# Closing experts of the mixture-of-experts stage: order of weight loads, PE steps and the split of the last down-projection load

A Trainium2 kernel in raw Bass, reviewed for correctness before it was run.

## The reference

~~~python
import math
import jax, jax.numpy as jnp
from jax import lax
import numpy as np
D_MODEL = 1024
BATCH = 1
SEQ = 256
DEPTH = 1
HEAD_DIM = 64
N_HEADS_SB = 8
N_HEADS_MOBA = 8
D_SB = N_HEADS_SB * HEAD_DIM
D_MOBA = N_HEADS_MOBA * HEAD_DIM
SB_Q_BLOCK = 128
MOBA_BLOCK = 256
MOBA_TOPK = 3
MOBA_Q_CHUNK = 16
REL_BUCKETS = 32
REL_MAX_DIST = 128
N_EXPERTS = 32
TOP_K = 4
D_EXPERT = D_MODEL
SWIGLU_LIMIT = 7.0
SWIGLU_ALPHA = 1.702
RMS_EPS = 1e-6
IN_SPLIT_POINTS = (D_SB, 2 * D_SB, 3 * D_SB, 3 * D_SB + D_MOBA, 3 * D_SB + 2 * D_MOBA, 3 * D_SB + 3 * D_MOBA, 3 * D_SB + 3 * D_MOBA + D_MODEL)
D_IN_PROJ = 3 * D_SB + 3 * D_MOBA + 2 * D_MODEL
kernel_name = "hybrid_stickbreak_moba_moe_block"
def rmsnorm(x, g):
    xf = x.astype(jnp.float32)
    var = jnp.mean(xf * xf, axis=-1, keepdims=True)
    return (xf * lax.rsqrt(var + RMS_EPS)).astype(x.dtype) * g
def split_heads(t, n_heads):
    B, S, _ = t.shape
    return t.reshape(B, S, n_heads, HEAD_DIM).transpose(0, 2, 1, 3)
def merge_heads(t):
    B, H, S, dh = t.shape
    return t.transpose(0, 2, 1, 3).reshape(B, S, H * dh)
def rel_bucket(dist):
    n = jnp.maximum(dist, 0)
    max_exact = REL_BUCKETS // 2
    nf = jnp.maximum(n, 1).astype(jnp.float32)
    large = max_exact + (jnp.log(nf / max_exact) / math.log(REL_MAX_DIST / max_exact)
                         * (REL_BUCKETS - max_exact)).astype(jnp.int32)
    large = jnp.minimum(large, REL_BUCKETS - 1)
    return jnp.where(n < max_exact, n, large)
def stick_breaking_attention(q, k, v):
    B, H, S, dh = q.shape
    nq = S // SB_Q_BLOCK
    qb = q.reshape(B, H, nq, SB_Q_BLOCK, dh).transpose(2, 0, 1, 3, 4)
    key_pos = jnp.arange(S)
    scale = 1.0 / math.sqrt(dh)
    def block(args):
        i, qi = args
        q_pos = i * SB_Q_BLOCK + jnp.arange(SB_Q_BLOCK)
        z = jnp.einsum('bhqd,bhkd->bhqk', qi, k).astype(jnp.float32) * scale
        causal = key_pos[None, :] < q_pos[:, None]
        log_keep = jnp.where(causal, -jax.nn.softplus(z), 0.0)
        tail = lax.cumsum(log_keep, axis=3, reverse=True) - log_keep
        a = jnp.where(causal, jnp.exp(jax.nn.log_sigmoid(z) + tail), 0.0)
        return jnp.einsum('bhqk,bhkd->bhqd', a.astype(v.dtype), v)
    out = lax.map(block, (jnp.arange(nq), qb))
    return out.transpose(1, 2, 0, 3, 4).reshape(B, H, S, dh)
_gather_blocks = jax.vmap(jax.vmap(lambda blk, idx: blk[idx]))
def moba_attention(q, k, v, rel_bias):
    B, H, S, dh = q.shape
    L = MOBA_BLOCK
    n_blk = -(-S // L)
    pad = n_blk * L - S
    kp = jnp.pad(k, ((0, 0), (0, 0), (0, pad), (0, 0)))
    vp = jnp.pad(v, ((0, 0), (0, 0), (0, pad), (0, 0)))
    k_blocks = kp.reshape(B, H, n_blk, L, dh)
    v_blocks = vp.reshape(B, H, n_blk, L, dh)
    k_mean = jnp.mean(k_blocks.astype(jnp.float32), axis=3)
    k_sel = min(MOBA_TOPK, n_blk)
    scale = 1.0 / math.sqrt(dh)
    C = MOBA_Q_CHUNK
    nq = S // C
    qc = q.reshape(B, H, nq, C, dh).transpose(2, 0, 1, 3, 4)
    offs = jnp.arange(L)
    rel_t = rel_bias.T
    head_idx = jnp.arange(H)[:, None, None, None]
    def chunk(args):
        i, qi = args
        q_pos = i * C + jnp.arange(C)
        own_blk = (i * C) // L
        gs = jnp.einsum('bhqd,bhnd->bhqn', qi.astype(jnp.float32), k_mean)
        past = jnp.arange(n_blk) < own_blk
        gs = jnp.where(past[None, None, None, :], gs, -jnp.inf)
        _, top = lax.top_k(gs, k_sel)
        sel_valid = top < own_blk
        kg = _gather_blocks(k_blocks, top)
        vg = _gather_blocks(v_blocks, top)
        s_past = jnp.einsum('bhqd,bhqmld->bhqml', qi, kg).astype(jnp.float32) * scale
        dist_past = q_pos[None, None, :, None, None] - (top[..., None] * L + offs)
        bias_past = rel_t[head_idx, rel_bucket(dist_past)]
        s_past = jnp.where(sel_valid[..., None], s_past + bias_past, -jnp.inf)
        k_own = lax.dynamic_slice_in_dim(k_blocks, own_blk, 1, axis=2)[:, :, 0]
        v_own = lax.dynamic_slice_in_dim(v_blocks, own_blk, 1, axis=2)[:, :, 0]
        s_own = jnp.einsum('bhqd,bhld->bhql', qi, k_own).astype(jnp.float32) * scale
        dist_own = q_pos[:, None] - (own_blk * L + offs)[None, :]
        bias_own = rel_t[:, rel_bucket(dist_own)]
        s_own = jnp.where((dist_own >= 0)[None, None], s_own + bias_own[None], -jnp.inf)
        scores = jnp.concatenate([s_past.reshape(B, H, C, k_sel * L), s_own], axis=-1)
        p = jax.nn.softmax(scores, axis=-1).astype(v.dtype)
        p_past = p[..., :k_sel * L].reshape(B, H, C, k_sel, L)
        p_own = p[..., k_sel * L:]
        return (jnp.einsum('bhqml,bhqmld->bhqd', p_past, vg)
                + jnp.einsum('bhql,bhld->bhqd', p_own, v_own))
    out = lax.map(chunk, (jnp.arange(nq), qc))
    return out.transpose(1, 2, 0, 3, 4).reshape(B, H, S, dh)
def moe_ffn(x, w_router, b_router, w_gate_up, b_gate_up, w_down, b_down):
    B, S, D = x.shape
    xt = x.reshape(B * S, D)
    logits = (xt @ w_router + b_router).astype(jnp.float32)
    top_val, top_idx = lax.top_k(logits, TOP_K)
    top_w = jax.nn.softmax(top_val, axis=-1)
    gates = jnp.sum(jax.nn.one_hot(top_idx, N_EXPERTS, dtype=jnp.float32) * top_w[..., None], axis=1)
    def expert_step(acc, params):
        wgu, bgu, wd, bd, g = params
        hgu = xt @ wgu + bgu
        gate = jnp.minimum(hgu[:, :D_EXPERT], SWIGLU_LIMIT)
        up = jnp.clip(hgu[:, D_EXPERT:], -SWIGLU_LIMIT, SWIGLU_LIMIT)
        y = ((up + 1.0) * (gate * jax.nn.sigmoid(SWIGLU_ALPHA * gate))) @ wd + bd
        return acc + g[:, None].astype(y.dtype) * y, None
    acc, _ = lax.scan(expert_step, jnp.zeros_like(xt), (w_gate_up, b_gate_up, w_down, b_down, gates.T))
    return acc.reshape(B, S, D)
def setup_inputs(seed: int = 0) -> dict:
    key = jax.random.key(seed)
    ks = jax.random.split(key, 15)
    f32 = jnp.float32
    nrm = lambda k, shape, s: jax.random.normal(k, shape, f32) * s
    return {
        "x": nrm(ks[0], (BATCH, SEQ, D_MODEL), 1.0),
        "norm_mix_g": 1.0 + nrm(ks[1], (DEPTH, D_MODEL), 0.02),
        "w_in": nrm(ks[2], (DEPTH, D_MODEL, D_IN_PROJ), D_MODEL ** -0.5),
        "w_proj_sb": nrm(ks[3], (DEPTH, D_SB, D_MODEL), D_SB ** -0.5),
        "w_proj_moba": nrm(ks[4], (DEPTH, D_MOBA, D_MODEL), D_MOBA ** -0.5),
        "w_out": nrm(ks[5], (DEPTH, D_MODEL, D_MODEL), D_MODEL ** -0.5),
        "rel_bias": nrm(ks[6], (REL_BUCKETS, N_HEADS_MOBA), 0.5),
        "norm_ffn_g": 1.0 + nrm(ks[7], (DEPTH, D_MODEL), 0.02),
        "w_router": nrm(ks[8], (DEPTH, D_MODEL, N_EXPERTS), D_MODEL ** -0.5),
        "b_router": nrm(ks[9], (DEPTH, N_EXPERTS), 0.01),
        "w_gate_up": nrm(ks[10], (DEPTH, N_EXPERTS, D_MODEL, 2 * D_EXPERT), D_MODEL ** -0.5),
        "b_gate_up": nrm(ks[11], (DEPTH, N_EXPERTS, 2 * D_EXPERT), 0.02),
        "w_down": nrm(ks[12], (DEPTH, N_EXPERTS, D_EXPERT, D_MODEL), D_EXPERT ** -0.5),
        "b_down": nrm(ks[13], (DEPTH, N_EXPERTS, D_MODEL), 0.02),
        "norm_final_g": 1.0 + nrm(ks[14], (D_MODEL,), 0.02),
    }
def reference(x, norm_mix_g, w_in, w_proj_sb, w_proj_moba, w_out, rel_bias, norm_ffn_g,
              w_router, b_router, w_gate_up, b_gate_up, w_down, b_down, norm_final_g):
    h = x
    for l in range(DEPTH):
        xn = rmsnorm(h, norm_mix_g[l])
        proj = xn @ w_in[l]
        q_sb, k_sb, v_sb, q_mb, k_mb, v_mb, g_sb, g_mb = jnp.split(proj, IN_SPLIT_POINTS, axis=-1)
        y_sb = stick_breaking_attention(split_heads(q_sb, N_HEADS_SB), split_heads(k_sb, N_HEADS_SB),
                                        split_heads(v_sb, N_HEADS_SB))
        y_mb = moba_attention(split_heads(q_mb, N_HEADS_MOBA), split_heads(k_mb, N_HEADS_MOBA),
                              split_heads(v_mb, N_HEADS_MOBA), rel_bias)
        merged = (jax.nn.sigmoid(g_sb) * (merge_heads(y_sb) @ w_proj_sb[l])
                  + jax.nn.sigmoid(g_mb) * (merge_heads(y_mb) @ w_proj_moba[l]))
        h = h + merged @ w_out[l]
        hn = rmsnorm(h, norm_ffn_g[l])
        h = h + moe_ffn(hn, w_router[l], b_router[l], w_gate_up[l], b_gate_up[l], w_down[l], b_down[l])
    return rmsnorm(h, norm_final_g)
_drawn_inputs = setup_inputs
def setup_inputs(seed=0):
    import zlib
    import numpy as np
    out = dict(_drawn_inputs(seed))
    spreads = {}
    factors = {'b_gate_up': 5.383, 'b_down': 6.134, 'norm_final_g': 2.876}
    for name, (base, spread) in spreads.items():
        noise = np.random.default_rng([zlib.crc32(name.encode()), seed]).standard_normal(out[name].shape)
        drawn = base * np.exp(spread * noise) if base else spread * noise
        out[name] = __import__('jax').numpy.asarray(drawn.astype(out[name].dtype))
    for name, factor in factors.items():
        out[name] = (out[name] * factor).astype(out[name].dtype)
    return out
~~~

## The kernel before

This version passed the check below.

Parts that the change does not touch are left out, as marked.

~~~python
from contextlib import ExitStack
import numpy as np
import concourse.bass as bass
from concourse import mybir
ALU = mybir.AluOpType
ACT = mybir.ActivationFunctionType
F32 = mybir.dt.float32
BF16 = mybir.dt.bfloat16
I32 = mybir.dt.int32
U32 = mybir.dt.uint32
AX_X = mybir.AxisListType.X
P = 128
HEAD_DIM = 64
REL_MAX_DIST = 128
TOP_K = 4
SWIGLU_LIMIT = 7.0
SWIGLU_ALPHA = 1.702
RMS_EPS = 1e-6
MASKED = -1.0e30
SLOTS = 64
def bucket_rows(buckets, width):
    dist = np.arange(width) - (P - 1)
# ... lines 23 to 29 left out
def hybrid_layer(nc, x, norm_mix_g, w_in, w_proj_sb, w_proj_moba, w_out, rel_bias, norm_ffn_g,
                 w_router, b_router, w_gate_up, b_gate_up, w_down, b_down, norm_final_g,
                 bucket_onehot, out):
    D = x.shape[2]
    T = x.shape[1]
    NT = T // P
    KD = D // P
    HSB = w_proj_sb.shape[1] // HEAD_DIM
    HMB = w_proj_moba.shape[1] // HEAD_DIM
    NH = HSB + HMB
    HALF = D // 2
    E = w_router.shape[2]
    BUCKETS = rel_bias.shape[0]
    UW = bucket_onehot.shape[1]
    SCALE = HEAD_DIM ** -0.5
    GU = 4
    DN = 2
    DN0 = 2 * GU
    RING = DN0 + DN
    SLOT = 4 * D
    AHEAD = 7
    TURN = 6
    MIXED = 3
    CH = 512
    NCH = w_in.shape[2] // CH
    TRI = 3 * P
    assert NT == 2 and KD == 8 and HSB == 8 and HMB == 8 and NCH == 10 and E == 32 and CH == HALF
    Q_SB, K_SB, V_SB, Q_MB, K_MB, V_MB = range(6)
# ... lines 58 to 69 left out
    NU = len(units)
    PLACE = dict(enumerate((0, 1, 2, 3, 6, 8, 9, 0, 1, 2)))
    LAST_UNIT = {c: max(n for n, u in enumerate(units) if u[1] == c) for c in range(NCH)}
    ctx = ExitStack()
    with ctx:
        def sb(name, shape, dt=F32):
            return ctx.enter_context(nc.sbuf_tensor(name, shape, dt))
        def sem(name):
            return ctx.enter_context(nc.semaphore(name))
        bank = [ctx.enter_context(nc.psum_tensor(f"bank{i}", [P, 512], F32)) for i in range(8)]
        z_bank = [bank[2], bank[3], bank[4], bank[7]]
        o_bank = [bank[5], bank[6]]
        PAIRS = NH // 2
        SB_PAIRS = HSB // 2
        ring = sb("ring", [P, RING, SLOT])
        resid = sb("resid", [P, NT, D])
        values = ring[:, 4, 0:NT * D].rearrange("p (t d) -> p t d", t=NT)
        bias = ring[:, 4, NT * D:SLOT].rearrange("p (h n) -> p h n", h=HMB)
        yT = ring[:, 5, 0:NH // 2 * T].rearrange("p (k n) -> p k n", n=T)
        att_s, att_w = (ring[:, 5, NH // 2 * T + 2 * TRI * i:NH // 2 * T + 2 * TRI * (i + 1)]
                        .rearrange("p (b n) -> p b n", b=2) for i in range(2))
        att_a, att_e = (ring[:, 7, KD * T + 2 * TRI * i:KD * T + 2 * TRI * (i + 1)]
                        .rearrange("p (b n) -> p b n", b=2) for i in range(2))
        colsT = ring[:, 7, 0:KD * T].rearrange("p (k n) -> p k n", k=KD)
        qkT = sb("qkT", [P, 16, T])
        gates = sb("gates", [P, NT, 2 * D])
# ... lines 96 to 121 left out
        gate_w = sb("gate_w", [P, NT, E])
        pick = sb("pick", [P, NT, E])
        rank = sb("rank", [P, NT, E])
        share = sb("share", [P, NT, E])
        top = sb("top", [P, NT, 8])
        cnt_i = sb("cnt_i", [P, 1], I32)
        cnt_f = sb("cnt_f", [P, 1])
        rrow = sb("rrow", [P, T])
        gslot = sb("gslot", [P, KD // 4, 4])
        pieces = [qkT[:, 4 * i:4 * i + 4, :].bitcast(BF16).rearrange("p a b -> p (a b)")
                  .rearrange("p (t d) -> p t d", t=NT) for i in range(3)]
        gatesT = gates[:, :, :].rearrange("p t d -> p (t d)").rearrange("p (g n) -> p g n", n=T)
        gate_t = gates[:, 0, 0:CH]
        sig_t = gates[:, 0, CH:2 * CH]
        up_t = gates[:, 0, 2 * CH:3 * CH]
        h_t = gates[:, 0, 3 * CH:4 * CH]
        y_t = gates[:, 1, 0:CH]
        y_last = gates[:, 1, 3 * CH:4 * CH]
        xeT = gates[:, 1, CH:2 * CH].rearrange("p (k s) -> p k s", k=KD)
        down_one = [resid[:, :, :].rearrange("p t d -> p (t d)"), extra[:, :]]
        xeT_one = y_last.rearrange("p (k s) -> p k s", k=KD)
        hT = gates[:, 1, 2 * CH:3 * CH].rearrange("p (c s) -> p c s", c=4)
        gateT = rrow[0:E, :]
        hot_sb = att_w[0:BUCKETS, 0, :]
        u_sb = att_e[0:HMB, 0, :]
        bdown_sb = qkT[0:E, 12:16, :].rearrange("p a b -> p (a b)")
        hT_last = gate_t.rearrange("p (c s) -> p c s", c=4)
        res2 = [qkT[:, 12:16, :].rearrange("p a b -> p (a b)"), gates[:, 0, 0:D]]
        trash = [t.rearrange("p t n -> p (t n)").bitcast(BF16) for t in
                 (onehot_w[:, :, :], onehot_g[:, :, :], scatter_w[:, :, :])] + [rrow[:, :].bitcast(BF16)]
        gfin = ring[:, 2, 0:D]
        hT_raw = gates[:, 1, :].rearrange("p (k n) -> p k n", k=KD)
        rawT = qkT[:, 8:16, :]
        diag = [att_s[:, t, 0:P] for t in range(NT)]
        u_dram = nc.dram_tensor("u_scratch", (HMB, UW), F32, kind="Internal").ap()
        def chunk_w(c):
            u = PLACE[c]
            return ring[:, u, :].rearrange("p (k n) -> p k n", k=KD)
        def flat(u0, u1):
            return ring[:, u0:u1, :].rearrange("p a b -> p (a b)")
        wp_sb = flat(3, 4).rearrange("p (k n) -> p k n", k=4)
        wp_mb = flat(6, 7).rearrange("p (k n) -> p k n", k=4)
        wo_sb = flat(8, 10).rearrange("p (k n) -> p k n", k=KD)
        x_in = sem("x_in")
        x_in2 = sem("x_in2")
        small_in = sem("small_in")
        u_in = sem("u_in")
        late_in = sem("late_in")
        first_in = [sem(f"first_in{q}") for q in range(4)]
        chunk_in = [sem(f"chunk_in{c}") for c in range(NCH)]
        proj_in = sem("proj_in")
        wout_in = sem("wout_in")
        slot_in = [sem(f"slot_in{s}") for s in range(RING)]
        half_in = sem("half_in")
        half_used = sem("half_used")
        spare_in = sem("spare_in")
        extra_in = sem("extra_in")
        gfin_in = sem("gfin_in")
        last_in = [sem(f"last_in{q}") for q in range(4)]
        consts = sem("consts")
        consts2 = sem("consts2")
        gcol_ps = sem("gcol_ps")
        gcol_rd = sem("gcol_rd")
        u_ps = sem("u_ps")
        u_rd = sem("u_rd")
        u_out = sem("u_out")
        bias_in = sem("bias_in")
        ssq = sem("ssq")
        rms_var = sem("rms_var")
        rms_std = sem("rms_std")
        raw_rd = sem("raw_rd")
        diag_rd = sem("diag_rd")
        rrow_ps = sem("rrow_ps")
        rrow_rd = sem("rrow_rd")
        normed = sem("normed")
        trans_ps = sem("trans_ps")
        cols_rd = sem("cols_rd")
        cols_act = sem("cols_act")
        unit_ps = sem("unit_ps")
        unit_rd = sem("unit_rd")
        z_ps = sem("z_ps")
        ln_rd = sem("ln_rd")
        softplus = sem("softplus")
        keep_rd = sem("keep_rd")
        mid_ps = sem("mid_ps")
        weight_raw = sem("weight_raw")
        weights_rd = sem("weights_rd")
        probT_rd = sem("probT_rd")
        score_rd = sem("score_rd")
        prob_raw = sem("prob_raw")
        prob_rd = sem("prob_rd")
        pv_ps = sem("pv_ps")
        pv_rd = sem("pv_rd")
        sigm_rd = sem("sigm_rd")
        out_ps = sem("out_ps")
        merged = sem("merged")
        hres_rd = sem("hres_rd")
        logit_ps = sem("logit_ps")
        pexp = sem("pexp")
        routed = sem("routed")
        weighted = sem("weighted")
        rank_ps = sem("rank_ps")
        gateT_ps = sem("gateT_ps")
        gateT_rd = sem("gateT_rd")
        count_rd = sem("count_rd")
        piece_rd = sem("piece_rd")
        bgu_rd = sem("bgu_rd")
        gain_rd = sem("gain_rd")
        turn_ps = sem("turn_ps")
        turn_d = sem("turn_d")
        turn_a = sem("turn_a")
        rstd_rd = sem("rstd_rd")
        left_p = sem("left_p")
        left_d = sem("left_d")
        third_rd = sem("third_rd")
        onehot_rd = sem("onehot_rd")
        weighted_rd = sem("weighted_rd")
# ... lines 239 to 241 left out
        gu_used = sem("gu_used")
        dn_used = sem("dn_used")
        gate_rd = sem("gate_rd")
        open_ps = sem("open_ps")
# ... lines 246 to 248 left out
        hT_ps = sem("hT_ps")
        hT_rd = sem("hT_rd")
        gT_ps = sem("gT_ps")
        gT_rd = sem("gT_rd")
# ... lines 253 to 275 left out
        def _(sp):
# ... lines 277 to 285 left out
            for c in range(1, AHEAD):
                load_chunk(c)
            sp.wait_ge(u_rd, 1)
            sp.dma_start(u_dram, u_sb[:, :]).then_inc(u_out, 16)
            sp.wait_ge(u_out, 16)
            sp.dma_start(bias[:, :, :], bass.AP(tensor=u_dram.tensor, offset=0, ap=[[1, P], [UW, HMB], [1, T]])
                         ).then_inc(bias_in, 16)
            for c in range(AHEAD, NCH):
                sp.wait_ge(unit_ps, LAST_UNIT[c - AHEAD] + 1)
                load_chunk(c)
            for c, w, src in ((3, wp_sb, w_proj_sb), (4, wp_mb, w_proj_moba)):
                sp.wait_ge(unit_ps, LAST_UNIT[c] + 1)
                sp.dma_start(w, src[0].rearrange("(k p) n -> p k n", p=P)).then_inc(proj_in, 16)
            sp.wait_ge(unit_ps, max(LAST_UNIT[5], LAST_UNIT[6]) + 1)
            sp.dma_start(wo_sb, w_out[0].rearrange("(k p) n -> p k n", p=P)).then_inc(wout_in, 16)
            gu = w_gate_up[0].rearrange("e (h p r) n -> e h p (r n)", p=P, r=4)
            dn = w_down[0].rearrange("e (s p r) n -> e s p (r n)", p=P, r=4)
            def rows_of(src, e, q):
                return src[e, q] if isinstance(e, int) else src[bass.ds(e, 1), q].rearrange("o p n -> p (o n)")
            def load_gu(e, base, s):
                part = slice(s % 2 * SLOT, (s % 2 + 1) * SLOT)
                sp.dma_start(ring[:, base + s, :], rows_of(gu, e, s // 2)[:, part]).then_inc(slot_in[base + s], 16)
            def load_gu_pair(e, base, h):
                sp.dma_start(flat(base + 2 * h, base + 2 * h + 2), rows_of(gu, e, h)).then_inc(slot_in[base + 2 * h], 16)
            def load_dn(e, q):
                sp.dma_start(ring[:, DN0 + q, :], rows_of(dn, e, q)).then_inc(slot_in[DN0 + q], 16)
            sp.wait_ge(unit_ps, LAST_UNIT[7] + 1)
            load_gu(0, 0, 0)
            sp.wait_ge(unit_ps, LAST_UNIT[8] + 1)
            load_gu(0, 0, 1)
            sp.wait_ge(unit_ps, NU)
            load_gu(0, 0, 2)
            sp.wait_ge(pv_ps, PAIRS)
            load_gu(1, GU, 0)
            load_gu(1, GU, 3)
            sp.wait_ge(out_ps, KD)
            load_gu(0, 0, 3)
            sp.wait_ge(out_ps, 2 * KD)
            load_gu(1, GU, 1)
            load_gu(1, GU, 2)
            sp.dma_start(extra[:, :], dn[1, 0][:, 2 * D:4 * D]).then_inc(extra_in, 16)
            sp.wait_ge(out_ps, 2 * KD + 4)
            for q in range(DN):
                load_dn(0, q)
            def load_gate_up(e, base, done, ss=range(GU)):
                for s in ss:
                    sp.wait_ge(gu_used, (e + done) * GU + (s + 1 - 2 * GU))
                    load_gu(e, base, s)
            def load_gate_up_wide(e, base, done, hs=range(2)):
                for h in hs:
                    sp.wait_ge(gu_used, (e + done) * GU + (2 * h + 2 - 2 * GU))
                    load_gu_pair(e, base, h)
            def load_down(e, done, qs=range(DN)):
                for q in qs:
                    sp.wait_ge(dn_used, (e + done) * DN + (q + 1 - DN))
                    load_dn(e, q)
            def last_down(done):
                sp.wait_ge(gu_used, (E - 2 + done) * GU + DN)
                sp.dma_start(ring[:, 0, :], dn[E - 1, 0]).then_inc(last_in[0], 16)
                sp.dma_start(ring[:, 1, 0:2 * D], dn[E - 1, 1][:, 0:2 * D]).then_inc(last_in[1], 16)
                sp.wait_ge(gu_used, (E - 2 + done) * GU + DN + 1)
                for j in (2, 3):
                    sp.dma_start(ring[:, 1, j * D:(j + 1) * D], dn[E - 1, 1][:, j * D:(j + 1) * D]).then_inc(last_in[j], 16)
            def experts(done):
                if isinstance(done, int):
                    sp.wait_ge(start_rd, 2 * NT)
                    sp.dma_start(down_one[0], dn[1, 0][:, 0:2 * D]).then_inc(spare_in, 16)
                    sp.wait_ge(half_used, 1)
                    sp.dma_start(ring[:, 0, 0:2 * D], rows_of(gu, 2, 0)[:, 0:2 * D]).then_inc(half_in, 16)
                    sp.wait_ge(gu_used, 1)
                    sp.dma_start(ring[:, 0, 2 * D:4 * D], rows_of(gu, 2, 0)[:, 2 * D:4 * D]).then_inc(slot_in[0], 16)
                    load_gate_up(2, 0, done, range(1, GU))
                    load_gate_up(3, GU, done)
                    load_down(1, done, range(1, DN))
                    sp.wait_ge(dn_used, 1)
                    load_dn(2, 0)
                else:
                    load_gate_up(2, 0, done)
                    load_gate_up(3, GU, done)
                    load_down(1, done)
                load_gate_up(4, 0, done)
                load_down(2, done, range(1, DN) if isinstance(done, int) else range(DN))
                load_gate_up(5, GU, done)
                load_down(3, done)
                load_gate_up(6, 0, done)
                load_down(4, done)
                with sp.Fori(2, TURN) as i:
                    load_gate_up_wide(i * 2 + 3, GU, done)
                    load_down(i * 2 + 1, done)
                    load_gate_up_wide(i * 2 + 4, 0, done)
                    load_down(i * 2 + 2, done)
                with sp.Fori(TURN, TURN + MIXED) as i:
                    load_gate_up_wide(i * 2 + 3, GU, done, range(0, 1))
                    load_down(i * 2 + 1, done)
                    load_gate_up_wide(i * 2 + 3, GU, done, range(1, 2))
                    load_gate_up_wide(i * 2 + 4, 0, done, range(0, 1))
                    load_down(i * 2 + 2, done)
                    load_gate_up_wide(i * 2 + 4, 0, done, range(1, 2))
                with sp.Fori(TURN + MIXED, E // 2 - 3) as i:
                    load_down(i * 2 + 1, done)
                    load_gate_up_wide(i * 2 + 3, GU, done)
                    load_down(i * 2 + 2, done)
                    load_gate_up_wide(i * 2 + 4, 0, done)
                load_down(E - 5, done)
                load_gate_up(E - 3, GU, done)
                load_down(E - 4, done)
                load_gate_up(E - 2, 0, done)
                load_down(E - 3, done)
                load_gate_up(E - 1, GU, done, range(0, 2))
                load_down(E - 2, done, range(0, 1))
                load_gate_up(E - 1, GU, done, range(2, GU))
                load_down(E - 2, done, range(1, DN))
                last_down(done)
            def another_pass(r):
                sp.wait_ge(dn_used, r * (E * DN))
                load_gate_up(0, 0, r * E)
                load_gate_up(1, GU, r * E)
                load_down(0, r * E)
                experts(r * E)
            experts(0)
            more_passes(sp, another_pass, most_tokens(sp))
            sp.dma_start(gfin, norm_final_g.rearrange("(o d) -> o d", o=1).to_broadcast([P, D])).then_inc(gfin_in, 16)
            for n in (1, 0, 2):
                sp.wait_ge(out_rd[n], 1)
                half = slice(n % 2 * CH, (n % 2 + 1) * CH)
                sp.dma_start(out[0].rearrange("(t p) d -> p t d", p=P)[:, n // 2, half], resid[:, n // 2, half]
                             ).then_inc(out_done, 16)
            sp.wait_ge(out_done, 16 * 2 * NT)
        @block.gpsimd
        def _(pool):
            steps = [0]
            def link(ins):
                steps[0] += 1
                ins.then_inc(pool_step, 1)
                pool.wait_ge(pool_step, steps[0])
            link(nc.gpsimd.memset(ident[:, :], 0.0))
            nc.gpsimd.affine_select(out=ident[:, :], in_=ident[:, :], compare_op=ALU.not_equal, fill=1.0, base=0,
                                    pattern=[[-1, P]], channel_multiplier=1).then_inc(consts, 1)
            nc.gpsimd.memset(neg_one[:, :], -1.0).then_inc(consts, 1)
            link(nc.gpsimd.memset(neg_tri[:, :], -1.0))
            nc.gpsimd.affine_select(out=neg_tri[:, :], in_=neg_tri[:, :], compare_op=ALU.is_ge, fill=0.0, base=0,
                                    pattern=[[-1, P]], channel_multiplier=1).then_inc(consts, 1)
            nc.gpsimd.memset(ones_bf[:, :], 1.0).then_inc(consts2, 1)
            link(nc.gpsimd.memset(before[:, :], 1.0))
            nc.gpsimd.affine_select(out=before[:, :], in_=before[:, :], compare_op=ALU.is_gt, fill=0.0, base=0,
                                    pattern=[[1, P]], channel_multiplier=-1).then_inc(consts2, 1)
            nc.gpsimd.iota(slot_no[:, :, :], pattern=[[0, 2 * NT], [1, SLOTS]], base=1, channel_multiplier=0,
                           allow_small_or_imprecise_dtypes=True).then_inc(consts2, 1)
            link(nc.gpsimd.memset(expert_row[:, :], 0.0))
            for a in range(3):
                ins = nc.gpsimd.affine_select(out=expert_row[:, :], in_=expert_row[:, :], compare_op=ALU.not_equal,
                                              fill=1.0, base=-a * E, pattern=[[-1, E + 1]], channel_multiplier=1)
                if a < 2:
                    link(ins)
            link(ins)
            def diagonal(t):
                return t.rearrange("p (b c) -> p b c", b=3)[:, 0:3:2, :]
            def mask(t, ready):
                nc.gpsimd.affine_select(out=diagonal(t), in_=diagonal(t), compare_op=ALU.is_gt, fill=0.0, base=0,
                                        pattern=[[0, 2], [1, P]], channel_multiplier=-1).then_inc(ready, 1)
            for p in range(SB_PAIRS + 1):
                for b in range(2):
                    if p >= 1:
                        pool.wait_ge(weight_raw, 2 * (p - 1) + b + 1)
                        mask(att_w[:, b, :], weights_rd)
                for b in range(2):
                    if p < SB_PAIRS:
                        pool.wait_ge(softplus, 2 * p + b + 1)
                        mask(att_s[:, b, :], keep_rd)
            def scaled_rows(t, cols):
# ... lines 456 to 461 left out
            pool.wait_ge(rstd_rd, 1)
            scaled_rows(0, slice(0, D))
            left_over(0, 0, slice(0, D), 1)
            left_over(1, 0, slice(0, D), 2)
            def experts(done):
                with pool.Fori(0, E) as e:
# ... lines 468 to 473 left out
        def _(act):
            steps = [0]
            def link(ins):
                steps[0] += 1
                ins.then_inc(act_step, 1)
                act.wait_ge(act_step, steps[0])
            def columns(half):
                for k in (4 * half + 2, 4 * half + 3):
                    act.wait_ge(trans_ps, 2 * (k // 2) + 2)
                    nc.scalar.activation(rawT[:, k, :], bank[2 + k // 2][:, (k % 2) * T:(k % 2) * T + T], ACT.Copy,
# ... lines 484 to 593 left out
            def start_rows(n, opened):
                act.wait_ge(open_ps, opened)
                nc.scalar.activation(bank[n][:, :], resid[:, n // 2, n % 2 * CH:(n % 2 + 1) * CH], ACT.Copy
                                     ).then_inc(start_rd, 1)
            low, high = slice(0, CH), slice(CH, D)
            square_part(0)
            turned(0)
            square_part(1)
            root(0)
            first_piece(0, slice(0, D))
            turned(1)
            square_part(2)
            next_piece(1, 0, slice(0, D), left_p, 1)
            turned(2)
            next_piece(2, 0, slice(0, D), left_p, 2)
            act.wait_ge(piece_rd, 3)
            act.dma_start(bdown_sb, b_down[0]).then_inc(late_in, 16)
# ... lines 611 to 631 left out
            def hidden_columns(g, to=hT):
                act.wait_ge(hT_ps, g + 1)
                nc.scalar.activation(to[:, :, :], bank[7][:, :].rearrange("p (c s) -> p c s", c=4), ACT.Copy
                                     ).then_inc(hT_rd, 1)
            def gate_sigmoid(g):
                act.wait_ge(gate_rd, g + 1)
                nc.scalar.activation(sig_t, gate_t, ACT.Sigmoid, scale=SWIGLU_ALPHA).then_inc(sig_rd, 1)
            def expert_rows(g, to=y_t, at=6):
                act.wait_ge(dn_used, g * DN + DN)
                nc.scalar.activation(to, bank[at][:, :], ACT.Copy).then_inc(y_rd, 1)
            def experts(done, first):
# ... lines 643 to 655 left out
                token_weights(done + (E - 1), onehot_w)
                hidden_columns(done + (E - 1), hT_last)
                expert_rows(done + (E - 2))
                expert_rows(done + (E - 1), y_last, 5)
# ... lines 660 to 690 left out
        def _(dve):
            steps = [0]
            V = nc.vector
# ... lines 694 to 697 left out
            def variance(col, squared, n):
# ... lines 699 to 702 left out
                link(V.reciprocal(stat[:, col + 6:col + 8], stat[:, col + 4:col + 6]))
            def columns(half):
                for k in (4 * half, 4 * half + 1):
                    dve.wait_ge(trans_ps, 2 * (k // 2) + 2)
                    V.tensor_scalar(rawT[:, k, :], bank[2 + k // 2][:, (k % 2) * T:(k % 2) * T + T], gcol[:, k:k + 1],
# ... lines 708 to 828 left out
            choose(1)
            def left_over(half, done):
                cols = slice(half * CH, (half + 1) * CH)
                dve.wait_ge(piece_rd, done)
                V.scalar_tensor_tensor(out=res2[1][:, cols], in0=resid[:, 1, cols], scalar=stat[:, 33:34],
                                       in1=pieces[0][:, 1, cols], op0=ALU.mult, op1=ALU.subtract).then_inc(left_d, 1)
            def third_piece(half, done):
                cols = slice(half * CH, (half + 1) * CH)
                dve.wait_ge(piece_rd, done)
                V.tensor_tensor(pieces[2][:, 1, cols], res2[1][:, cols], pieces[1][:, 1, cols], ALU.subtract
# ... lines 839 to 949 left out
            def gain(n):
                half = slice(n % 2 * CH, (n % 2 + 1) * CH)
                V.tensor_tensor(resid[:, n // 2, half], bank[n][:, :], gfin[:, half], ALU.mult).then_inc(gained, 1)
            dve.wait_ge(scattered, 1)
            dve.wait_ge(gfin_in, 16)
# ... lines 955 to 969 left out
        def _(pe):
# ... lines 971 to 1201 left out
            def scatter_tile(t, weights, y):
                for c in range(2):
                    r = slice(SLOTS * c, SLOTS * (c + 1))
                    ins = mm(bank[2 * t + c][:, :], weights[r, t, :], y[r, :], start=False, stop=True,
                             skip_group_check=True)
                return ins
            def gate_up(g, ks, base, uses, odd=None, xe=xeT):
                if ks[0] == 0:
                    pe.wait_ge(sel_rd, g + 1)
# ... lines 1211 to 1215 left out
                for k in ks:
                    if k % 4 == 0:
                        pe.wait_ge(slot_in[base + k // 2], uses * 16)
                    elif k % 2 == 0 and odd is not None:
                        pe.wait_ge(slot_in[base + k // 2], (odd if k % 4 == 2 else uses) * 16)
                    for i in range(2):
                        for c in range(2):
                            n0 = (k % 2) * 2 * D + i * D + c * CH
                            ins = mm(bank[4 + i][SLOTS * c:SLOTS * (c + 1), :], xe[:, k, :],
                                     ring[:, base + k // 2, n0:n0 + CH], start=False, stop=k == KD - 1)
                    if k % 2 == 1:
                        ins.then_inc(gu_used, 1)
                    elif isinstance(g, int) and g == 0 and k == 0:
                        ins.then_inc(half_used, 1)
            def scatter_rows(g):
                pe.wait_ge(y_rd, g + 1)
                pe.wait_ge(gT_rd, g + 1)
                for t in range(NT):
                    scatter_tile(t, scatter_w, y_t)
            def last_scatters(g):
                pe.wait_ge(y_rd, g)
                pe.wait_ge(gT_rd, g + 1)
                scatter_tile(0, scatter_w, y_t)
                pe.wait_ge(y_rd, g + 1)
                scatter_tile(0, onehot_w, y_last).then_inc(scattered, 1)
                scatter_tile(1, scatter_w, y_t)
                scatter_tile(1, onehot_w, y_last).then_inc(scattered, 1)
            def weight_columns(g):
                pe.wait_ge(weighted_rd, g + 1)
                for t in range(NT):
                    ins = tp(bank[7][:, t * P:(t + 1) * P], onehot_g[:, t, :], ident[:, :])
                ins.then_inc(gT_ps, 1)
            def hidden_columns(g):
                pe.wait_ge(h_rd, g + 1)
                for c in range(4):
                    ins = tp(bank[7][:, c * P:(c + 1) * P], h_t[:, c::4], ident[:, :])
                ins.then_inc(hT_ps, 1)
            def down_rows(s, place, js, ready, uses, columns=hT, to=6):
                pe.wait_ge(ready, uses * 16)
                for j in js:
                    k = 4 * s + j
                    rows = columns[:, j, SLOTS * s:SLOTS * s + SLOTS]
                    for c in range(2):
                        ins = mm(bank[to][SLOTS * c:SLOTS * (c + 1), :], rows,
                                 ring[:, place, j * D + c * CH:j * D + (c + 1) * CH], start=k == 0, stop=k == KD - 1)
                return ins
            def down(g, uses, ss=range(DN), fewer=1):
                pe.wait_ge(hT_rd, g + 1)
                for s in ss:
                    down_rows(s, DN0 + s, range(4), slot_in[DN0 + s], uses - fewer if s == 0 else uses
                              ).then_inc(dn_used, 1)
            def down_one_rows():
                pe.wait_ge(hT_rd, 2)
                for j in range(4):
                    if j == 0:
                        pe.wait_ge(spare_in, 16)
                    if j == 2:
                        pe.wait_ge(extra_in, 16)
                    part = down_one[j // 2]
                    for c in range(2):
                        n0 = j % 2 * D + c * CH
                        ins = mm(bank[6][SLOTS * c:SLOTS * (c + 1), :], hT[:, j, 0:SLOTS], part[:, n0:n0 + CH],
                                 start=j == 0, stop=False)
                ins.then_inc(dn_used, 1)
                down(1, 2, range(1, DN))
            def last_down(g, uses):
                pe.wait_ge(hT_rd, g + 1)
                down_rows(0, 0, range(4), last_in[0], uses, hT_last, 5).then_inc(dn_used, 1)
                down_rows(1, 1, range(0, 2), last_in[1], uses, hT_last, 5)
                down_rows(1, 1, range(2, 3), last_in[2], uses, hT_last, 5)
                down_rows(1, 1, range(3, 4), last_in[3], uses, hT_last, 5).then_inc(dn_used, 1)
            def expert(g, scatters, more, base, gu_uses, dn_uses, odd=None, xe=xeT, fewer=1, one=False):
                gate_up(g, (0, 1), base, gu_uses, odd, xe)
                if scatters:
                    scatter_rows(g - 2)
                weight_columns(g - 1)
                gate_up(g, (2, 3), base, gu_uses, odd, xe)
                pe.wait_ge(gT_rd, g)
                hidden_columns(g - 1)
                gate_up(g, (4, 5), base, gu_uses, odd, xe)
                pe.wait_ge(hT_rd, g)
                if more:
                    gather(g + 2)
                gate_up(g, (6, 7), base, gu_uses, odd, xe)
                if scatters:
                    pe.wait_ge(y_rd, g - 1)
                if one:
                    down_one_rows()
                else:
                    down(g - 1, dn_uses, fewer=fewer)
            def last_expert(g, gu_uses, dn_uses, odd):
                gate_up(g, (0, 1), GU, gu_uses, odd)
                scatter_rows(g - 2)
                weight_columns(g - 1)
                gate_up(g, (2, 3), GU, gu_uses, odd)
                pe.wait_ge(gT_rd, g)
                hidden_columns(g - 1)
                pe.wait_ge(y_rd, g - 1)
                down(g - 1, dn_uses, range(0, 1))
                gate_up(g, (4, 5, 6, 7), GU, gu_uses, odd)
                weight_columns(g)
                down_rows(1, DN0 + 1, range(0, 3), slot_in[DN0 + 1], dn_uses)
                pe.wait_ge(gT_rd, g + 1)
                hidden_columns(g)
                down_rows(1, DN0 + 1, range(3, 4), slot_in[DN0 + 1], dn_uses).then_inc(dn_used, 1)
            def down_bias(n):
                t, c = divmod(n, 2)
                mm(bank[n][:, :], gateT[:, t * P:(t + 1) * P], bdown_sb[:, c * CH:(c + 1) * CH],
                   start=False, stop=True, skip_group_check=True)
            def experts(done, r):
                passes = 0 if r is None else r
                gu_before, dn_before = passes * (E // 2), passes * (E - 1)
                if r is None:
                    first_gather()
                else:
                    gather(done + 1)
                gate_up(done, (0, 1, 2, 3, 4), 0, gu_before + 1, 5 * passes + 1)
                gather(done + 2)
                if r is None:
                    pe.wait_ge(weighted, 1)
                    for t in range(NT):
                        ins = tp(bank[6][0:E, t * P:(t + 1) * P], gate_w[:, t, :], ident[:, :])
                    ins.then_inc(gateT_ps, 1)
                gate_up(done, (5, 6, 7), 0, gu_before + 1, 5 * passes + 1)
                if r is None:
                    pe.wait_ge(gateT_rd, 1)
                    pe.wait_ge(late_in, 16 * 7)
                    pe.wait_ge(start_rd, 2 * NT)
                    down_bias(0)
                    pe.wait_ge(gate_rd, 1)
                    pe.wait_ge(up_raw, 1)
                    expert(1, False, True, GU, gu_before + 1, dn_before + 1, 5 * passes + 1, xeT_one, fewer=0)
                else:
                    expert(done + 1, False, True, GU, gu_before + 1, dn_before + 1, 5 * passes + 1)
                if r is None:
                    pe.wait_ge(start_rd, 2 * NT)
                    pe.wait_ge(half_in, 16)
                expert(done + 2, True, True, 0, gu_before + 2, dn_before + 2, 5 * passes + 2, one=r is None)
                expert(done + 3, True, True, GU, gu_before + 2, dn_before + 3, 5 * passes + 2)
                if r is None:
                    for n in range(1, 2 * NT):
                        down_bias(n)
                expert(done + 4, True, True, 0, gu_before + 3, dn_before + 4, 5 * passes + 3)
                expert(done + 5, True, True, GU, gu_before + 3, dn_before + 5, 5 * passes + 3)
                expert(done + 6, True, True, 0, gu_before + 4, dn_before + 6, 5 * passes + 4)
                with pe.Fori(3, E // 2 - 2) as i:
                    expert(i * 2 + (done + 1), True, True, GU, i + (gu_before + 1), i * 2 + (dn_before + 1))
                    expert(i * 2 + (done + 2), True, True, 0, i + (gu_before + 2), i * 2 + (dn_before + 2))
                expert(done + (E - 3), True, True, GU, gu_before + E // 2 - 1, dn_before + (E - 3), 5 * passes + 4)
                expert(done + (E - 2), True, True, 0, gu_before + E // 2, dn_before + (E - 2), 5 * passes + 5)
                last_expert(done + (E - 1), gu_before + E // 2, dn_before + (E - 1), 5 * passes + 5)
                last_down(done + (E - 1), passes + 1)
                last_scatters(done + (E - 1))
            experts(0, None)
            more_passes(pe, lambda r: experts(r * E, r), most_tokens(pe))
_INS = ['x', 'norm_mix_g', 'w_in', 'w_proj_sb', 'w_proj_moba', 'w_out', 'rel_bias', 'norm_ffn_g', 'w_router',
        'b_router', 'w_gate_up', 'b_gate_up', 'w_down', 'b_down', 'norm_final_g']
def kernel(**inputs):
    import concourse.bacc as _bacc
# ... lines 1375 to 1379 left out
    for name, a in held.items():
        arrays[f"in_{name}_dram"] = a
        args.append(nc.dram_tensor(f"in_{name}_dram", a.shape, mybir.dt.from_np(a.dtype), kind="ExternalInput").ap())
    out = nc.dram_tensor("out_0_dram", (1, 256, 1024), F32, kind="ExternalOutput").ap()
# ... lines 1384 to 1387 left out
~~~

## The change

The change tightens the tail of the expert pipeline. The last expert's gate/up weights are now all requested before the down weights of the expert before it. The tensor engine follows the same order: it finishes the last gate/up product, starts the weight-column transposes, and only then runs the previous expert's down projection. The first four-row slab of the last down weights arrives as two halves, each with its own semaphore, so its first matmuls can start after half the bytes have landed.

~~~diff
--- before.py
+++ after.py
@@ -176,8 +176,9 @@
         half_used = sem("half_used")
         spare_in = sem("spare_in")
         extra_in = sem("extra_in")
         gfin_in = sem("gfin_in")
+        lead_in = sem("lead_in")
         last_in = [sem(f"last_in{q}") for q in range(4)]
         consts = sem("consts")
         consts2 = sem("consts2")
         gcol_ps = sem("gcol_ps")
@@ -340,9 +341,11 @@
                     sp.wait_ge(dn_used, (e + done) * DN + (q + 1 - DN))
                     load_dn(e, q)
             def last_down(done):
                 sp.wait_ge(gu_used, (E - 2 + done) * GU + DN)
-                sp.dma_start(ring[:, 0, :], dn[E - 1, 0]).then_inc(last_in[0], 16)
+                for h in range(2):
+                    half = slice(2 * D * h, 2 * D * (h + 1))
+                    sp.dma_start(ring[:, 0, half], dn[E - 1, 0][:, half]).then_inc(last_in[0] if h == 0 else lead_in, 16)
                 sp.dma_start(ring[:, 1, 0:2 * D], dn[E - 1, 1][:, 0:2 * D]).then_inc(last_in[1], 16)
                 sp.wait_ge(gu_used, (E - 2 + done) * GU + DN + 1)
                 for j in (2, 3):
                     sp.dma_start(ring[:, 1, j * D:(j + 1) * D], dn[E - 1, 1][:, j * D:(j + 1) * D]).then_inc(last_in[j], 16)
@@ -390,12 +393,10 @@
                 load_gate_up(E - 3, GU, done)
                 load_down(E - 4, done)
                 load_gate_up(E - 2, 0, done)
                 load_down(E - 3, done)
-                load_gate_up(E - 1, GU, done, range(0, 2))
-                load_down(E - 2, done, range(0, 1))
-                load_gate_up(E - 1, GU, done, range(2, GU))
-                load_down(E - 2, done, range(1, DN))
+                load_gate_up(E - 1, GU, done)
+                load_down(E - 2, done)
                 last_down(done)
             def another_pass(r):
                 sp.wait_ge(dn_used, r * (E * DN))
                 load_gate_up(0, 0, r * E)
@@ -1279,9 +1280,10 @@
                 ins.then_inc(dn_used, 1)
                 down(1, 2, range(1, DN))
             def last_down(g, uses):
                 pe.wait_ge(hT_rd, g + 1)
-                down_rows(0, 0, range(4), last_in[0], uses, hT_last, 5).then_inc(dn_used, 1)
+                down_rows(0, 0, range(0, 2), last_in[0], uses, hT_last, 5)
+                down_rows(0, 0, range(2, 4), lead_in, uses, hT_last, 5).then_inc(dn_used, 1)
                 down_rows(1, 1, range(0, 2), last_in[1], uses, hT_last, 5)
                 down_rows(1, 1, range(2, 3), last_in[2], uses, hT_last, 5)
                 down_rows(1, 1, range(3, 4), last_in[3], uses, hT_last, 5).then_inc(dn_used, 1)
             def expert(g, scatters, more, base, gu_uses, dn_uses, odd=None, xe=xeT, fewer=1, one=False):
@@ -1309,12 +1311,13 @@
                 weight_columns(g - 1)
                 gate_up(g, (2, 3), GU, gu_uses, odd)
                 pe.wait_ge(gT_rd, g)
                 hidden_columns(g - 1)
+                gate_up(g, (4, 5, 6, 7), GU, gu_uses, odd)
+                pe.wait_ge(hT_rd, g)
+                weight_columns(g)
                 pe.wait_ge(y_rd, g - 1)
                 down(g - 1, dn_uses, range(0, 1))
-                gate_up(g, (4, 5, 6, 7), GU, gu_uses, odd)
-                weight_columns(g)
                 down_rows(1, DN0 + 1, range(0, 3), slot_in[DN0 + 1], dn_uses)
                 pe.wait_ge(gT_rd, g + 1)
                 hidden_columns(g)
                 down_rows(1, DN0 + 1, range(3, 4), slot_in[DN0 + 1], dn_uses).then_inc(dn_used, 1)
~~~

## The check

The check is the build for the chip, then a run in the instruction-level simulator with its race detector on. The run must end, and the outputs must be finite and agree with the reference within bounds. The ways it can end:

A. it passes
B. a data race: two accesses to the same memory (SBUF, PSUM or DRAM) that nothing orders, a PSUM bank conflict among them
C. a semaphore race: a wait that different increments can meet, or an increment or clear that is not ordered with a wait and can change what the wait sees
D. deadlock or hang: instructions wait on each other for ever, whether the build finds the cycle, the simulator stops, or the run times out
E. NaN or inf turns up in an output or on the way
F. wrong values: finite, but they differ from the reference by more than the check allows
G. a read of memory that was never written or still holds another tile's data, or an access out of bounds
H. the build refuses the kernel: no space, an operand or instruction that the hardware rules do not allow, or a check of the builder such as low-precision accumulation
I. the chip stops the program with an error

## The review, before the run

Numbers below are for the first pass, with E=32, GU=4, DN=2 and g=31 in `last_expert`.

**Bank 7, the riskiest place.** `weight_columns(g)` now runs before `down(g - 1, ...)`. That call used to supply the `hT_rd` wait protecting bank 7 from being overwritten while ACT still copied expert 30's hidden columns. The new code adds `pe.wait_ge(hT_rd, g)` just before `weight_columns(g)`, so hT_rd>=31 still orders ACT's read before PE's write. The earlier bank 7 use, the weight columns of expert 30, is closed by `pe.wait_ge(gT_rd, g)` before `hidden_columns(g - 1)`. `hidden_columns(g)` still follows `pe.wait_ge(gT_rd, g + 1)`. No gather remains in this function.

**Bank 6.** Expert 29's rows must leave before down(30) opens the bank. `pe.wait_ge(y_rd, g - 1)` still precedes `down`, and `scatter_rows(g - 2)` has already required it. The accumulation opens at k==0 and closes at k==7. Only bank 7 transposes come between.

**Banks 4 and 5.** The last four gate/up steps of expert 31 now run right after `hidden_columns(g - 1)`. `last_down` overwrites bank 5 only after hT_rd>=32. That wait implies h_t of expert 31 exists and bank 5 has been read.

**SBUF reuse.**
- h_t: expert 31's gate/up still finishes after the transposes of expert 30's h_t on the same in-order engine.
- hT: expert 31's columns go to `hT_last`, so the late `down_rows(1, DN0 + 1, range(3, 4), ...)` still reads expert 30's data.
- scatter_w: `scatter_rows(29)` precedes `weight_columns(30)`, and expert 31's weights go to onehot_w.
- y_t: `expert_rows(30)` waits for dn_used=62, after `scatter_rows(29)`.

**Deadlock.**
- SP now waits gu_used 117, 118, 119, 120 for expert 31's loads. All four are met by expert 29's gate/up.
- SP then waits dn_used 59 and 60, both produced by down(29) inside expert 30. Expert 30 needs only loads issued earlier.
- `last_down` waits gu_used 122 and 123, from expert 30.
- PE consumes gate/up 31 before down 30, which matches the new load order.
- dn_used=61 moves later, but no visible wait needs exactly 61. `expert_rows(30)` needs 62 and sits after `hidden_columns(31)` on ACT, and PE issues `hidden_columns(31)` before the increment to 62.
- `weighted_rd` 32 was already required before the second down slab. Ordinary experts already place gate/up before the previous down.

**Counts.**
- slot_in[DN0]: 30 loads (experts 0 and 2 to 30) against uses-1=30.
- slot_in[DN0+1]: 31 loads against 31.
- slot_in[5] and slot_in[7]: five narrow loads (experts 1, 3, 5, 29, 31) against odd=5.
- last_in[0] and lead_in: one increment of 16 per pass, waited at 16*(passes+1). Each half has its own semaphore, so neither completion can satisfy the other's wait. The Trainium skill's "DMA: Bandwidth & Descriptors" page warns about exactly that sharing.

**Split load.** Half 0 covers columns 0:2D, which `down_rows` reads for j=0,1. Half 1 covers 2D:4D for j=2,3. The destination slot 0 was last read by expert 30's k=0,1, and gu_used>=122 covers it. Only the second PE call increments dn_used, so the totals stay 63 and 64. In a further pass, slot 0 is reloaded only after `sp.wait_ge(dn_used, r * (E * DN))`.

**Numerics and build.** The k order of every accumulation is unchanged, and the slices are the same kind as the existing `dn[E - 1, 1][:, 0:2 * D]`. One semaphore is added. The visible declarations come to a little over a hundred, below the 256 that the Trainium skill's overview page gives. The left-out lines and any reserved semaphores keep this from being fully closed.

**Least trusted place.** It is the moved `weight_columns(g)`, because the ACT, DVE and Pool bodies that feed weighted_rd and gT_rd are partly left out. Everything they can depend on (gate/up 31, weight columns 30, hidden columns 30) still precedes it on PE.

Chances: A 93%, B 2%, C 1%, D 2%, E 0.3%, F 0.7%, G 0.3%, H 0.5%, I 0.2%.

Forecast: A

## The result

The version passed the check. It also gave the right result on a Trainium2 chip.

## An earlier try

An earlier version of this change failed with a data race:

~~~text
PsumBankConflict: PSUM bank conflict (core 0): PE WRITE(bank7) and the earlier Activation READ(bank7) both use PSUM bank 7, partitions 0-31, and nothing orders them: the earlier instruction is Activation instruction #286 and engine PE is only synchronized with Activation instructions through #285. Two engines may not access one 2048-byte PSUM bank within the same 32-partition quadrant at the same time, reads included and whether or not their bytes overlap (here partitions 0-127 on Activation and 0-127 on PE): the bank is one single-ported RAM per partition and the hardware does not arbitrate. On trn2 the NEFF runs to completion and NRT reports TRAINIUM_NC_ERROR_TYPE_PSUM_COLLISION (NRT_EXEC_COMPLETED_WITH_ERR, code 1004), a colliding read can return corrupted data and a colliding Activation or DVE write is mostly dropped; measured for every pairing of a PE write, an Activation read or write and a DVE read or write in one block, clean across quadrants and across banks. Order the two with a semaphore wait, or put them on different banks. (neuron-cc's scheduler fences such pairs, in a pass concourse does not run; Tile serializes the accesses to each PSUM bank.)
[cut]
~~~

From that version to this one:

~~~diff
--- before.py
+++ after.py
@@ -1307,18 +1307,19 @@
                     down(g - 1, dn_uses, fewer=fewer)
             def last_expert(g, gu_uses, dn_uses, odd):
                 gate_up(g, (0, 1), GU, gu_uses, odd)
                 scatter_rows(g - 2)
                 weight_columns(g - 1)
                 gate_up(g, (2, 3), GU, gu_uses, odd)
                 pe.wait_ge(gT_rd, g)
                 hidden_columns(g - 1)
                 gate_up(g, (4, 5, 6, 7), GU, gu_uses, odd)
+                pe.wait_ge(hT_rd, g)
                 weight_columns(g)
                 pe.wait_ge(y_rd, g - 1)
                 down(g - 1, dn_uses, range(0, 1))
                 down_rows(1, DN0 + 1, range(0, 3), slot_in[DN0 + 1], dn_uses)
                 pe.wait_ge(gT_rd, g + 1)
                 hidden_columns(g)
                 down_rows(1, DN0 + 1, range(3, 4), slot_in[DN0 + 1], dn_uses).then_inc(dn_used, 1)
             def down_bias(n):
                 t, c = divmod(n, 2)
~~~

## Which parts matter

Each of these was run through the same check:

- the change without its part at lines 344 to 344 (from `sp.dma_start(ring[:, 0, :], dn[E - 1, 0]).then_inc(last_in[0], 16)`) of the kernel before: deadlocked ("DeadlockException: Deadlock detected! / simulate(): machine quiescent with 41 timeline(s) still parked — deadlock: /   core 0 I-1052: parked on SemWait { wait: SyncWait { sync_type: semaphore, id: 222, ant_name: Some("out_rd1"), wait_mode: sem_ge_imm, wait_value: Some(1), wait_reg: None }, receive_overhead_ns: 0 }")
- the change without its part at lines 1283 to 1283 (from `down_rows(0, 0, range(4), last_in[0], uses, hT_last, 5).then_inc(dn_us`) of the kernel before: failed with a data race ("RaceCondition: Single-core race (core 0) / READ(ring) without proper synchronization with prior op WRITE(ring) that updates lead_in to 16, but this READ only waited on lead_in >= 0. The prior op is SDMA packets on HWDGE queue of SP (qSPDynamicHW) engines 0,1,2,3,4,5,6,7,8,9,10,11,12,13,14,15 (#169 on engine 0). / Prior Instruction I-453 :  SP DMACopy out=[dt.float32@ring_set+2048:[[40960, 128], [1, 2048]]] in=[dt.float32@in_w_down_dram_set+32507904:[[4096, 128], [1, 2048]]] queue=qSPDynamicHW mode=Copy oob_is_err=True cce_op=AluOpType.bypass single_packe")

## Why

The change edits the programs of two engines, SP and PE, in the kernel's tail. Two of its parts, and the wait that protects the moved transposes, are settled by runs.

**Bank 7 on the PE.** Here g is 31. `hidden_columns(g - 1)` writes bank 7, and ACT copies that bank to `hT` and increments `hT_rd` to 31. `weight_columns(g)` then writes bank 7 again.

Before the change, `down(g - 1, dn_uses, range(0, 1))` stood between the two. Its first line is `pe.wait_ge(hT_rd, g + 1)`, which for argument 30 is `hT_rd` >= 31. Anything after it was therefore safe against ACT's read.

The change puts `weight_columns(g)` before that call. Its own wait, `pe.wait_ge(weighted_rd, g + 1)`, did not order ACT's copy. The earlier try had exactly this order and failed: "PE WRITE(bank7) and the earlier Activation READ(bank7) both use PSUM bank 7". PE was synchronized only through Activation #285, and the read was #286. The four gate/up steps in between give ACT time but no order.

The diff to this version is the single line `pe.wait_ge(hT_rd, g)`, and it removes the report. It cannot lock up: `hT_rd` 31 follows from `hT_ps` 31, which PE raised earlier in the same function. The wait inside `down` is now redundant here, and harmless.

**The split down load.** `down_rows` reads rows j at `j * D`, so j = 0, 1 lie in columns 0:2D and j = 2, 3 in 2D:4D. SP signals the halves on `last_in[0]` and `lead_in`. PE takes j = 0, 1 after the first and j = 2, 3 after the second.

With the PE part left out, one `down_rows(0, 0, range(4), last_in[0], ...)` reads all four after the first half. The run reported a READ of ring that "only waited on lead_in >= 0". The conflicting DMA writes `ring_set+2048` from offset 32507904, which is 31 · 1048576 + 2048: expert 31, second half.

With the SP part left out, the single load still signals `last_in[0]`, but nothing raises `lead_in`. In PE's `last_down`, the range(0, 2) call passes and the range(2, 4) call would wait for ever. SP has by then left its own `last_down` and stands at its later output loop, whose first wait is n = 1. The printed line shows an instruction parked on `out_rd1`, the wait of that loop. That it is SP's and that PE is the root are read from the code; the printed line names no engine.

**Counts.** Only the range(2, 4) call increments `dn_used`, so the first slab still counts once: 63, then 64. An increment on both calls would shift every later `dn_used` wait; not run.

**The new load order on SP.** Expert 31's four loads wait for `gu_used` 117 to 120, all raised by expert 29. The loads for expert 30's down wait for `dn_used` 59 and 60, raised by down(29) inside expert 30. Neither needs a load that SP issues later. PE now consumes gate/up 31 before down(30), in the same order.

**Banks 5 and 6.** `pe.wait_ge(y_rd, g - 1)` still stands before bank 6 is reopened. `last_down` writes bank 5 only after `hT_rd` >= 32.

**What is not settled.** The load reorder and the PE reorder were not run apart from each other, so which one pays is unknown. In the run without the SP part, SP stood at its output loop and not at the `dn_used` wait of a further pass, so a further pass through `more_passes` was most likely not exercised and its counts are not settled by a run. The ACT, DVE and Pool code behind `weighted_rd` is partly left out; the passing run covers it.

## On a chip

The result states that this version also gave the right output on a Trainium2 chip, so little stays open beyond other inputs and timings. The Trainium skill's PSUM page says the hardware does not arbitrate a bank shared by two engines: such a run ends with an error status and possibly wrong data. A correct chip run is consistent with the bank 7 order but does not prove it, since a missing wait can go unnoticed when the timing is kind; the order itself rests on the `hT_rd` wait in the code.

## The review in hindsight

The forecast of A was right. The deciding step is the bank 7 paragraph. It noticed that the moved `down(g - 1, ...)` "used to supply the `hT_rd` wait protecting bank 7" and then found the replacement `pe.wait_ge(hT_rd, g)`. The earlier try shows that without that line the check fails with the very conflict the paragraph describes.

The split load was also closed on the right ground: one semaphore per half, columns matched to j, and one `dn_used` increment for the slab. Both runs with a part left out confirm that the two sides need each other.

The least trusted place it named, the moved `weight_columns(g)`, is where the earlier try broke. No real flaw in the argument.

## What to carry to other kernels

When a call is moved past another, list the waits inside the call it passes, because code after that call may have relied on them without saying so. Here a bank reuse was protected only by a wait inside `down`, and the wait had to be written out once the order changed. Long work between two accesses is no order: four gate/up steps did not stop the bank 7 conflict. When one load is split in two, change producer and consumer together: the consumer side alone deadlocked, and the producer side alone raced.
